# A change to a kernel

A Trainium2 kernel in raw Bass. Each change is traced through the code before it is run; then its result is given, and at the end why.

## The inputs

From the reference program:

~~~python
D_MODEL = 1024
BATCH = 1
SEQ = 2048
DEPTH = 1
A_HEADS = 4
A_DK = 128
A_DV = 128
A_QK = A_HEADS * A_DK
A_WIDTH = A_HEADS * A_DV
CHUNK = 64
B_HEADS = 8
B_KV_HEADS = 2
B_HEAD_DIM = 64
B_GROUP = B_HEADS // B_KV_HEADS
B_WIDTH = B_HEADS * B_HEAD_DIM
B_KV = B_KV_HEADS * B_HEAD_DIM
WINDOW = 128
BLOCK = 128
MIX_WIDTH = A_WIDTH + B_WIDTH
D_FF = -(-8 * D_MODEL // (3 * 256)) * 256
EPS = 1e-6
IN_SIZES = (A_QK, A_QK, A_WIDTH, A_WIDTH, B_WIDTH, B_KV, B_KV)
IN_COLS = sum(IN_SIZES)
SPLITS = tuple(int(s) for s in np.cumsum(IN_SIZES)[:-1])
kernel_name = 'hymba_hgrn2_swa_sink_alibi_block'
_drawn_inputs = setup_inputs
def setup_inputs(seed: int = 0) -> dict:
    key = jax.random.key(seed)
    ks = jax.random.split(key, 13)
    f32 = jnp.float32
    nrm = lambda k, shape, scale: jax.random.normal(k, shape, f32) * scale
    return {
        'x': jax.random.normal(ks[0], (BATCH, SEQ, D_MODEL), f32),
        'ln1_g': 1.0 + nrm(ks[1], (DEPTH, D_MODEL), 0.02),
        'w_in': nrm(ks[2], (DEPTH, D_MODEL, IN_COLS), D_MODEL ** -0.5),
        'lb_logits': nrm(ks[3], (DEPTH + 1, A_QK), 0.1),
        'hgrn_norm_g': 1.0 + nrm(ks[4], (DEPTH, A_WIDTH), 0.02),
        'attn_sinks': nrm(ks[5], (DEPTH, B_HEADS), 0.5),
        'attn_norm_g': 1.0 + nrm(ks[6], (DEPTH, B_WIDTH), 0.02),
        'w_out': nrm(ks[7], (DEPTH, MIX_WIDTH, D_MODEL), MIX_WIDTH ** -0.5),
        'ln2_g': 1.0 + nrm(ks[8], (DEPTH, D_MODEL), 0.02),
        'w_gate': nrm(ks[9], (DEPTH, D_MODEL, D_FF), D_MODEL ** -0.5),
        'w_up': nrm(ks[10], (DEPTH, D_MODEL, D_FF), D_MODEL ** -0.5),
        'w_down': nrm(ks[11], (DEPTH, D_FF, D_MODEL), D_FF ** -0.5),
        'final_g': 1.0 + nrm(ks[12], (D_MODEL,), 0.02),
    }
def setup_inputs(seed=0):
    import zlib
    import numpy as np
    out = dict(_drawn_inputs(seed))
    spreads = {}
    factors = {'lb_logits': 8.0,
     'hgrn_norm_g': 8.0,
     'attn_sinks': 3.336,
     'attn_norm_g': 4.602,
     'ln2_g': 4.975,
     'final_g': 2.888}
    for name, (base, spread) in spreads.items():
        noise = np.random.default_rng([zlib.crc32(name.encode()), seed]).standard_normal(out[name].shape)
        drawn = base * np.exp(spread * noise) if base else spread * noise
        out[name] = __import__('jax').numpy.asarray(drawn.astype(out[name].dtype))
    for name, factor in factors.items():
        out[name] = (out[name] * factor).astype(out[name].dtype)
    return out
~~~

## The kernel

This version passes the check below. Parts that the changes do not touch are left out, as marked.

~~~python
import math
from contextlib import ExitStack
import concourse.bass as bass
from concourse import mybir
F32 = mybir.dt.float32
F32R = mybir.dt.float32r
I32 = mybir.dt.int32
ALU = mybir.AluOpType
ACT = mybir.ActivationFunctionType
AX_X = mybir.AxisListType.X
P = 128
T = 512
TB = T // P
CHUNK = 64
# ... lines 15 to 17 left out
PAIRS = 4
BLOCK = 128
EPS = 1e-6
MASKED = -1e30
STEPS = PAIRS * TB
# ... lines 23 to 35 left out
SCORE, PROBS, P_TURN, PV = 2, 3, 4, 5
# ... lines 37 to 46 left out
KH = 4
LEAD = 3
CRING = 4
# ... lines 50 to 67 left out
    if slot in Q_SLOT:
# ... lines 69 to 71 left out
def head_part(slot):
    for a, first in enumerate(F_SLOT):
        if 0 <= slot - first < 4:
            return a, slot - first
# ... lines 76 to 81 stand in the diff
                  w_gate, w_up, w_down, final_g, out):
    S, D = x.shape[1], x.shape[2]
    FF = w_gate.shape[2]
# ... lines 85 to 113 left out
    with ExitStack() as ctx:
        def sem(name):
            return ctx.enter_context(nc.semaphore(name))
        def sems(name, n):
            return [sem(f"{name}{i}") for i in range(n)]
        K = 1024
        LOWER, MIDDLE, TOP = 16512, 128 * K, 229344
        ctx.enter_context(nc.sbuf_tensor("memory", [P, (TOP - LOWER) // 4], F32))
        def at(name, shape, offset, dt=F32):
            return nc.alloc_sbuf_tensor_at(name, list(shape), dt, offset=offset)
# ... lines 124 to 138 left out
        dist_at = small_at + 2 * K
        os_at = dist_at + 5 * K
        xs_at = os_at + 8 * K
        h_at = xs_at + 8 * K
        mix_at = h_at + 16 * K
        assert mix_at + 28 * 2 * K <= TOP
# ... lines 145 to 151 left out
        kk = at("kk", (P, 2, KV, T + BLOCK), kk_at, F32R)
        kst = at("kst", (P, TB, P), kst_at)
# ... lines 154 to 161 stand in the diff
        xs = [at(f"xs{i}", (P, D), xs_at + 4 * K * i) for i in range(2)]
        h_main = [at(f"h{b}", (P, D), h_at + 4 * K * b) for b in range(TB)]
        h_last = [at(f"h_last{b}", (P, D), kk_at + 4 * K * b) for b in range(TB)]
        small = [small_at]
        def sb(name, shape):
            place = small[0]
            small[0] += (4 * math.prod(shape[1:]) + 31) // 32 * 32
            assert small[0] <= dist_at
# ... lines 170 to 172 left out
        ga = sb("ga", [P, HEADS]); gb = sb("gb", [P, PAIRS])
# ... lines 174 to 183 left out
        mx = sb("mx", [P, 2]); nm = sb("nm", [P, 2, 2]); nms = sb("nms", [P, 2])
# ... lines 185 to 193 left out
        qs = [[tile(f"qs{i}{j}", 4 + 2 * i + j, dt=F32R) for j in range(2)] for i in range(2)]
        oT = [tile(f"oT{i}", 8 + i) for i in range(PAIRS)]
        pr = [tile(f"pr{i}", 12 + i) for i in range(2)]
        pr_dump = tile("pr_dump", 12, (P, D))
        pT = [tile(f"pT{i}", 14 + i) for i in range(2)]
# ... lines 199 to 256 left out
        def wait_u_stored(eng, it, j=7):
            for n in range(4):
                eng.wait_ge(s_us[n], 32 * it + 16 * ((j - n) // 4 + 1))
        M = [ctx.enter_context(nc.psum_tensor(f"M{i}", [P, T], F32)) for i in range(4)]
        X = [ctx.enter_context(nc.psum_tensor(f"X{i}", [P, T], F32)) for i in range(4)]
# ... lines 262 to 270 left out
        s_ini = sem("s_ini")
        s_ini2 = sem("s_ini2")
# ... lines 273 to 280 left out
        s_xss = sem("s_xss")
# ... lines 282 to 304 left out
        s_vals = sem("s_vals")
        s_q = sem("s_q")
# ... lines 307 to 317 stand in the diff
        s_pv = sem("s_pv")
        s_oT = sem("s_oT")
# ... lines 320 to 323 left out
        s_srr = sem("s_srr")
        s_smul = sem("s_smul")
# ... lines 326 to 332 stand in the diff
        s_tg = sem("s_tg")
        s_f = sem("s_f")
# ... lines 335 to 376 left out
        s_ring = sems("s_ring", CRING)
# ... lines 378 to 391 left out
        s_crr = sem("s_crr")
        s_fin = sem("s_fin")
# ... lines 394 to 400 stand in the diff
            if slot == K_SLOT:
                eng.wait_ge(s_k, it * 4 + 4)
            elif slot == V_SLOT:
                eng.wait_ge(s_bvT, it + 1)
            elif slot in Q_SLOT:
                eng.wait_ge(s_q, it * 2 * PAIRS + 2 * Q_SLOT.index(slot) + 2)
# ... lines 407 to 414 left out
        def row_loads(p, rr):
            return p * len(range(rr % CRING, NR, CRING)) + rr // CRING + 1
# ... lines 417 to 435 left out
        def _(sp):
# ... lines 437 to 468 left out
            def load_ffn(p, g, halves=(0, 1)):
# ... lines 470 to 476 left out
                for half in halves:
                    if p == 0 and g == 0:
                        sp.wait_ge(s_lo[half], NSB * UH)
                    rows = slice(KH * half, KH * half + KH)
# ... lines 481 to 527 left out
            def load_row(p, rr):
                q, j = divmod(rr, NJ)
                if rr >= CRING:
                    sp.wait_ge(s_row, p * NR + rr - CRING + 1)
                elif rr == 0 and p == 0:
                    wait_u_stored(sp, NSB - 1)
                elif rr == 1:
                    sp.wait_ge(s_flo, NQ * (p + 1))
                elif rr == 2:
                    sp.wait_ge(s_blk, 3 * NG * (p + 1))
                    sp.wait_ge(s_u, (NSB - 1) * TB + 2 * TB)
                elif rr == 3:
                    sp.wait_ge(s_c21[1], NJ * (p + 1))
                    sp.wait_ge(s_sst, 48 * (NJ * (p + 1) - 1))
                ring = RING[rr % CRING][2]
                combined, k, half = WEIGHT_HALF[q]
                if combined:
                    sp.wait_ge(s_ts, 16 * NJ)
                sp.dma_start(ring[:, 0, :], (t_scr if combined else w_down_k)[2 * j + k, :, half * T:(half + 1) * T]
                             ).then_inc(s_ring[rr % CRING], 16)
                done = p * NJ + (j + 1 if q == 0 else NJ)
                if q in (0, 1, 4, 6):
                    sp.wait_ge(s_ast[{0: 0, 1: 3, 4: 2, 6: 1}[q]], 16 * done)
                else:
                    sp.wait_ge(s_sst, 48 * done)
                sp.dma_start(ring[:, 1, :], a_scr[p, q, j, :, :]).then_inc(s_ring[rr % CRING], 16)
# ... lines 554 to 623 left out
            def ffn(p):
# ... lines 625 to 629 left out
                for g in range(NG):
# ... lines 631 to 646 left out
                    else:
                        last = j == NJ - 1
                        store_a(p, j, 0)
                        if last:
                            load_row(p, 0)
# ... lines 652 to 656 left out
                        if last:
                            load_row(p, 1)
                            load_row(p, 2)
# ... lines 660 to 665 stand in the diff
                    if p == 0 and g == 6:
                        store_u(NSB - 1, 2)
                        store_u(NSB - 1, 3)
            def down(p):
                pieces = {}
# ... lines 671 to 677 stand in the diff
                            if p + 1 < NPAIR:
                                load_operand(p + 1, OPERAND_NAMES[what], part)
# ... lines 680 to 719 left out
        def _(pe):
# ... lines 721 to 725 left out
            def out_product(bank, s, k, kk, b, first, last):
                rows = [w[s][:, 4 * kk:4 * kk + 4, :].rearrange("p c n -> p (c n)") for w in (whi, wlo)]
# ... lines 728 to 788 left out
            def v_values(it):
                pe.wait_ge(s_bvT, it + 1)
                pe.wait_ge(s_h, it * KD)
                for b in range(TB):
                    last = tr(X[1][:, b * P:(b + 1) * P], ivT[:, b * P:(b + 1) * P], ident[:, :])
                last.then_inc(s_vtr, 1)
            def scores(it, i):
                p, b = divmod(i, TB)
                if i == 0:
                    pe.wait_ge(s_k, it * 4 + 4)
                    pe.wait_ge(s_h, it * KD)
                if b == 0:
                    pe.wait_ge(s_q, it * 2 * PAIRS + 2 * p + 2)
                if i:
                    pe.wait_ge(s_bias, it * STEPS + i)
                for par in range(2):
                    for part in range(2):
                        last = mm(X[0][:, par * 2 * BLOCK:(par + 1) * 2 * BLOCK],
                                  qs[p % 2][par][:, b * P:(b + 1) * P],
                                  kk[:, part, p // 2, b * P:b * P + 2 * BLOCK], start=(part == 0), stop=(part == 1))
                last.then_inc(s_score, 1)
            def p_turn(it, i):
                pe.wait_ge(s_prob, it * STEPS + i + 1)
                if i:
# ... lines 813 to 819 stand in the diff
                p, b = divmod(i, TB)
                g = p // 2
                pe.wait_ge(s_pT, it * STEPS + i + 1)
                if b == 0 and p:
                    pe.wait_ge(s_oT, it * PAIRS + p)
                for par in range(2):
# ... lines 826 to 832 stand in the diff
                pe.wait_ge(s_iv, it * HEADS + a + 1)
                if a:
# ... lines 835 to 837 left out
                for b in range(TB):
                    last = tr(X[3][:, b * P:(b + 1) * P], ivT[:, b * P:(b + 1) * P], ident[:, :])
                last.then_inc(s_ivtr, 1)
            def keys(it, a):
# ... lines 842 to 847 left out
                for b in range(TB):
                    last = mm(X[2][:, b * P:(b + 1) * P], key[:, b * P:(b + 1) * P],
# ... lines 850 to 857 left out
            def update(it, a):
                pe.wait_ge(s_kz, it * HEADS + a + 1)
                pe.wait_ge(s_am, it * HEADS + a + 1)
                for b in range(TB):
                    for c in range(2):
                        rows = slice(CHUNK * c, CHUNK * c + CHUNK)
# ... lines 864 to 883 left out
            def u_turn(it, j):
# ... lines 885 to 892 left out
                else:
# ... lines 894 to 897 left out
                    else:
                        pe.wait_ge(s_bias, (it + 1) * STEPS + STEPS)
# ... lines 900 to 903 left out
            def slots(it):
                for slot in range(SLOTS):
# ... lines 906 to 914 left out
                    if a is not None:
                        head_turn(it, a)
                    a = head_at(slot, UPDATE)
                    if a is not None and slot != OUT_A:
# ... lines 919 to 921 left out
                    if slot == SWA_SUM:
                        pe.wait_ge(s_oacc, it * (PAIRS - 1) + PAIRS - 1)
                        sums(X[1], sqs[0], s_ssum)
# ... lines 925 to 940 stand in the diff
                    pe.wait_ge(s_lo[n % 2], it * UH + n // 2 + 1)
                    for b, bank in enumerate(B_BANKS):
                        if c == 0 and bank == 1:
                            pe.wait_ge(s_yb, it * PAIRS + PAIRS)
                        if c == 0 and bank == 0 and it:
                            pe.wait_ge(s_uev, it * 2 * TB)
                        for kk, k in enumerate(B_KS[c]):
                            last = out_product(X[bank][:, :], n % 2, k, kk, b, k == 0, k == KD - 1)
# ... lines 949 to 1046 left out
        def _(act):
# ... lines 1048 to 1084 left out
            def iv_turn(it, a):
# ... lines 1086 to 1088 left out
                A(iv[:, :], X[3][:, :], ACT.Copy).then_inc(s_ivt, 1)
            def key_turn(it, a):
# ... lines 1091 to 1093 left out
                A(kst[:, :, :], X[3][:, :].rearrange("p (b k) -> p b k", b=TB), ACT.Copy).then_inc(s_kz, 1)
            def output(it, a):
# ... lines 1096 to 1099 left out
                for b in range(TB):
                    tokens = slice(b * P, (b + 1) * P)
                    A(sqo[:, tokens], X[2][:, tokens], ACT.Square, accum_out=oss[:, b:b + 1]).then_inc(s_sq, 1)
# ... lines 1103 to 1105 left out
            def head_mul(it, a):
                act.wait_ge(s_ya, it * HEADS + a + 1)
                A(yhi[:, a, :], gate[a % 2][:, :], ACT.Copy).then_inc(s_yahi, 1)
            def scores(it, i):
# ... lines 1110 to 1126 stand in the diff
                    act.wait_ge(s_oT, it * PAIRS + p + 1)
                    if p >= 2:
                        act.wait_ge(s_oacc, it * (PAIRS - 1) + p - 1)
                    elif it:
                        act.wait_ge(s_hss, it * TB)
                    A(sqs[min(p, 1)][:, :], oT[p][:, :], ACT.Square).then_inc(s_osq, 1)
            def swa_hi(it, p):
                act.wait_ge(s_yb, it * PAIRS + p + 1)
                A(yhi[:, HEADS + p, :], oT[p][:, :], ACT.Copy).then_inc(s_ybhi, 1)
            def u_out(it, j):
# ... lines 1137 to 1141 left out
                else:
                    act.wait_ge(s_score, (it + 1) * STEPS + STEPS)
                    act.wait_ge(s_u, (it + 1) * TB)
                A(u_tile(it, j)[:, :], X[0 if it < NSB - 1 else 2 + j % 2][:, :], ACT.Copy).then_inc(s_uev, 1)
# ... lines 1146 to 1170 left out
            def slots(it):
                for slot in range(SLOTS):
# ... lines 1173 to 1179 left out
                    bank = M[slot % 3][:, :]
                    if slot < IN_GROUPS:
                        act.wait_ge(s_group, it * UNITS + slot + 1)
                    if slot == V_SLOT:
                        A(ivT[:, :], bank, ACT.Copy).then_inc(s_bvT, 1)
                    if slot == BV_TURN:
                        act.wait_ge(s_vtr, it + 1)
                        act.wait_ge(s_vcar, it + 1)
                        A(vals[:, 1:TB + 1, :], X[1][:, :].rearrange("p (b k) -> p b k", b=TB),
                          ACT.Copy).then_inc(s_vals, 1)
                    if slot == K_SLOT:
                        act.wait_ge(s_kcar, it + 1)
                        for g in range(KV):
                            rows = slice(64 * g, 64 * g + 64)
                            for half in (rows, slice(64 - 64 * g, 128 - 64 * g)):
                                A(kk[half, 0, g, BLOCK:BLOCK + T], bank[rows, :], ACT.Copy).then_inc(s_khi, 1)
                    if slot in Q_SLOT:
                        p = Q_SLOT.index(slot)
                        if p >= 2:
                            act.wait_ge(s_score, it * STEPS + (p - 1) * TB)
                        elif it >= 2:
                            for par in range(2):
# ... lines 1202 to 1208 stand in the diff
                        head_group(it, a, part, bank)
                    a = head_at(slot, NORM_MUL)
                    if a is not None:
# ... lines 1212 to 1214 left out
                    if slot == SWA_SUM:
                        act.wait_ge(s_ssum, it + 1)
                        A(snrm[:, :], X[1][:, 0:TB], ACT.Sqrt, scale=1.0 / (PAIRS * P),
# ... lines 1218 to 1224 stand in the diff
                        if i is not None:
                            step(it, i)
                    for offset, step in ((V_TURN, iv_turn), (OUTPUT, output), (NORM_SUM, head_sum)):
                        a = head_at(slot, offset)
                        if a is not None:
                            step(it, a)
                    if it and 0 <= slot - UT_SLOT < 2 * TB:
                        u_out(it - 1, slot - UT_SLOT)
                    if 0 <= slot - X_SCALE < 3 and it + 1 == NSB:
# ... lines 1234 to 1239 stand in the diff
                            swa_hi(it, p)
            def out_b(it):
# ... lines 1242 to 1438 left out
        def _(dve):
            V = nc.vector
            def parameters():
                dve.wait_ge(s_par, 5 * 16)
                V.tensor_tensor(f_mul[:, :], lbl[:, 0, :], lbl[:, 1, :], ALU.max).then_inc(s_ini2, 1)
                dve.wait_ge(s_ini2, 1)
                for l in range(2):
                    V.tensor_tensor(lbs[:, 2 + l, :], lbl[:, l, :], f_mul[:, :], ALU.subtract).then_inc(s_ini2, 1)
                dve.wait_ge(s_ini3, 2)
                V.tensor_tensor(f_add[:, :], lbs[:, 0, :], lbs[:, 1, :], ALU.add).then_inc(s_ini2, 1)
                dve.wait_ge(s_ini2, 4)
                V.reciprocal(f_mul[:, :], f_add[:, :]).then_inc(s_ini2, 1)
                dve.wait_ge(s_ini2, 5)
                V.tensor_tensor(lbs[:, 2, :], lbs[:, 0, :], f_mul[:, :], ALU.mult).then_inc(s_ini2, 1)
                dve.wait_ge(s_ini2, 6)
                V.tensor_scalar(f_mul[:, :], lbs[:, 2, :], -0.5, 0.5, ALU.mult, ALU.add).then_inc(s_ini2, 1)
                V.tensor_scalar(f_add[:, :], lbs[:, 2, :], 0.5, 0.5, ALU.mult, ALU.add).then_inc(s_ini2, 1)
# ... lines 1456 to 1462 stand in the diff
                V.tensor_tensor(wlo[s][:, :, :], raw[s][:, :, :], whi[s][:, :, :].bitcast(F32),
                                ALU.subtract).then_inc(s_lo[s], 1)
            def x_rn(it, b0, b1):
                n = roots_of(it, b0)
                dve.wait_ge(s_xroot, n)
                V.reciprocal(xrn[:, b0:b1], xnrm[:, b0:b1]).then_inc(s_xr, 1)
            def x_scale(it, b, x):
                dve.wait_ge(s_xr, roots_of(it, b))
                V.scalar_tensor_tensor(out=x[:, :], in0=x[:, :], scalar=xrn[:, b:b + 1], in1=g1row[:, :],
                                       op0=ALU.mult, op1=ALU.mult).then_inc(s_xn, 1)
            def x_lo(it, b):
                columns = slice(b * P, (b + 1) * P)
                for half, bank in enumerate(prep_banks(it, b)):
                    uh, ul = (u[:, 4 * half:4 * half + 4, columns] for u in (uhi, ulo))
                    dve.wait_ge(s_xuhi, it * 2 * TB + 2 * b + half + 1)
                    V.tensor_tensor(ul, bank[:, :].rearrange("p (c t) -> p c t", c=4), uh.bitcast(F32),
                                    ALU.subtract).then_inc(s_xulo, 1)
            def denominators(it, i):
# ... lines 1481 to 1514 stand in the diff
                if part == 0:
                    dve.wait_ge(s_tf, n + 1)
                    V.tensor_scalar(forget[:, :], forget[:, :], f_mul[:, a:a + 1], f_add[:, a:a + 1],
                                    ALU.mult, ALU.add).then_inc(s_f, 1)
# ... lines 1519 to 1521 left out
                    for c in range(NCH):
                        r = slice(c * CHUNK, (c + 1) * CHUNK)
                        last = V.tensor_tensor_scan(cum[w][:, r], forget[:, r], ones[:, 0:CHUNK], 1.0, ALU.mult, ALU.mult)
                    last.then_inc(s_cum, 1)
                if part == 1:
                    dve.wait_ge(s_tq, n + 1)
                    V.scalar_tensor_tensor(out=gateq[:, :], in0=gateq[:, :], scalar=1.0, in1=bank,
                                           op0=ALU.add, op1=ALU.mult).then_inc(s_qs, 1)
# ... lines 1530 to 1532 left out
                    V.scalar_tensor_tensor(out=qdec[w][:, :], in0=gateq[:, :], scalar=0.5, in1=cum[w][:, :],
                                           op0=ALU.mult, op1=ALU.mult).then_inc(s_qdec, 1)
                if part in (1, 2):
                    half = slice((part - 1) * (T // 2), part * (T // 2))
# ... lines 1537 to 1570 left out
            def head_sum(it, a):
                n = it * HEADS + a
                dve.wait_ge(s_arr, n + 1)
                V.tensor_tensor(sqo[:, :].rearrange("p (b v) -> p b v", b=TB),
                                X[2][:, :].rearrange("p (b v) -> p b v", b=TB),
                                hrnrm[:, :].rearrange("p (b o) -> p b o", o=1).broadcast_to([P, TB, P]),
                                ALU.mult).then_inc(s_y1, 1)
                if it and a == 0:
                    h_rroot(it - 1)
            def head_mul(it, a):
# ... lines 1581 to 1583 left out
                V.scalar_tensor_tensor(out=gate[a % 2][:, :], in0=X[3][:, :], scalar=ga[:, a:a + 1],
                                       in1=gate[a % 2][:, :], op0=ALU.mult, op1=ALU.mult).then_inc(s_ya, 1)
            def head_lo(it, a):
                dve.wait_ge(s_yahi, it * HEADS + a + 1)
                V.tensor_tensor(ylo[:, a, :], gate[a % 2][:, :], yhi[:, a, :].bitcast(F32),
                                ALU.subtract).then_inc(s_yalo, 1)
            def swa_mul(it, p):
                dve.wait_ge(s_osq, it * PAIRS + p + 1)
                V.scalar_tensor_tensor(out=oT[p][:, :], in0=oT[p][:, :], scalar=gb[:, p:p + 1],
                                       in1=X[1][:, :], op0=ALU.mult, op1=ALU.mult).then_inc(s_yb, 1)
            def swa_lo(it, p):
                dve.wait_ge(s_ybhi, it * PAIRS + p + 1)
                V.tensor_tensor(ylo[:, HEADS + p, :], oT[p][:, :], yhi[:, HEADS + p, :].bitcast(F32),
                                ALU.subtract).then_inc(s_yblo, 1)
            def slots(it):
                for slot in range(SLOTS):
# ... lines 1600 to 1605 stand in the diff
                        wait_unit_used(dve, it, n)
                        make_lo(it, n)
                    if mul is not None:
                        head_mul(it, mul)
                    bank = M[slot % 3][:, :]
                    if slot == K_SLOT:
                        dve.wait_ge(s_khi, it * 4 + 4)
                        for g in range(KV):
                            rows = slice(64 * g, 64 * g + 64)
                            for half in (rows, slice(64 - 64 * g, 128 - 64 * g)):
                                V.tensor_tensor(kk[half, 1, g, BLOCK:BLOCK + T], bank[rows, :],
                                                kk[rows, 0, g, BLOCK:BLOCK + T].bitcast(F32),
                                                ALU.subtract).then_inc(s_k, 1)
                    if slot in Q_SLOT:
                        p = Q_SLOT.index(slot)
# ... lines 1621 to 1635 stand in the diff
                    if mul is not None:
                        head_lo(it, mul)
                    if slot == SWA_SUM:
                        dve.wait_ge(s_sroot, it + 1)
                        V.reciprocal(srnrm[:, :], snrm[:, :]).then_inc(s_srr, 1)
                    if slot == SWA_MUL:
                        dve.wait_ge(s_smul, it + 1)
                        swa_mul(it, 0)
                    for offset, step in ((KEYS, keys), (UPDATE, update), (NORM_SUM, head_sum)):
# ... lines 1645 to 1650 stand in the diff
                            swa_mul(it, p)
                        for p in range(1, PAIRS):
# ... lines 1653 to 1668 left out
            def out_b(it):
# ... lines 1670 to 1674 left out
                def add(c):
# ... lines 1676 to 1958 left out
            def last_left(b):
                dve.wait_ge(s_croot, 2 * p + 2 + b)
                dve.wait_ge(s_fin, 2 * TB * p + TB)
                V.reciprocal(rnrm[:, b:b + 1], nrm[:, b:b + 1]).then_inc(s_crr, 1)
                dve.wait_ge(s_crr, 2 * p + 2 + b)
                left = res[1][b][:, 0:T]
                V.scalar_tensor_tensor(out=left, in0=left, scalar=rnrm[:, b:b + 1], in1=gfrow[:, 0:T],
                                       op0=ALU.mult, op1=ALU.mult).then_inc(s_fin, 1)
# ... lines 1967 to 1976 left out
        def _(pool):
# ... lines 1978 to 1981 left out
            G.affine_select(out=ident[:, :], in_=ident[:, :], compare_op=ALU.not_equal, fill=1.0, base=0,
                            pattern=[[-1, P]], channel_multiplier=1).then_inc(s_idn, 1)
            G.memset(ones[:, :], 1.0).then_inc(s_ini, 1)
            G.memset(kk[:, :, :, :].bitcast(F32), 0.0).then_inc(s_ini, 1)
            G.memset(vals[:, :, :], 0.0).then_inc(s_ini, 1)
# ... lines 1987 to 2009 stand in the diff
            def key_steps(it, a):
                n = it * HEADS + a
# ... lines 2012 to 2014 left out
                G.tensor_tensor(key[:, :], ones[:, 0:1].broadcast_to([P, T]), forget[:, :],
                                ALU.subtract).then_inc(s_key0, 1)
                pool.wait_ge(s_key0, n + 1)
                pool.wait_ge(s_inv, 2 * n + 2)
                G.tensor_tensor(key[:, :], key[:, :], cuminv[:, :], ALU.mult).then_inc(s_key, 1)
                pool.wait_ge(s_key, n + 1)
                ends = cum[a % 2][:, :].rearrange("p (c t) -> p c t", c=NCH)[:, :, CHUNK - 1:CHUNK]
                G.tensor_tensor(kstate[:, :].rearrange("p (c t) -> p c t", c=NCH),
# ... lines 2023 to 2035 stand in the diff
                    pool.wait_ge(s_oacc, it * (PAIRS - 1) + p - 1)
                G.tensor_tensor(sqs[0][:, :], sqs[0][:, :], sqs[1][:, :], ALU.add).then_inc(s_oacc, 1)
            def head_factor(it, a):
# ... lines 2039 to 2042 left out
                G.tensor_scalar(hnrm[:, :], oss[:, :], 1.0 / P, EPS, ALU.mult, ALU.add).then_inc(s_aroot, 1)
# ... lines 2044 to 2046 left out
                G.tensor_tensor(hrnrm[:, :], hnrm[:, :], power[:, 0:1].broadcast_to([P, TB]),
                                ALU.pow).then_inc(s_arr, 1)
            def carry_state(it, a):
# ... lines 2050 to 2054 left out
                copy(state[:, a, :], st[1][:, 3, :]).then_inc(s_scar, 1)
            def slots(it):
                for slot in range(SLOTS):
                    if slot == 0:
                        if it:
                            pool.wait_ge(s_score, it * STEPS)
# ... lines 2061 to 2116 left out
~~~

## The check

Each version is built for the chip and then run in the instruction-level simulator with its race detector on. The run must end, and the outputs must be finite and agree with the reference within bounds. A version can fail by a data race, a semaphore race, a deadlock, NaN or inf, wrong values, a read of memory that it has not written, or a refusal by the build. The simulator fills memory that was never written with NaN and refuses most reads of bytes that still belong to an earlier tile.

## Change 1, to the kernel above

~~~diff
--- before.py
+++ after.py
@@ -76,6 +76,8 @@
     return None, None
 def head_at(slot, offset):
     return F_SLOT.index(slot - offset) if slot - offset in F_SLOT else None
+def slope_of(p, par):
+    return 2.0 ** -(2 * p + par + 1)
 def step_at(slot, first):
     return slot - first if 0 <= slot - first < STEPS else None
 def block_program(nc, x, ln1_g, w_in, lb_logits, hgrn_norm_g, attn_sinks, attn_norm_g, w_out, ln2_g,
@@ -154,8 +156,10 @@
         state = at("state", (P, HEADS, P), state_at)
         g1row = at("g1row", (P, D), g1_at)
         gu = [at(f"gu{i}", (P, T), gu_at + 2 * K * i) for i in range(2)]
-        dist = at("dist", (P, 2 * BLOCK), dist_at)
-        dist0 = at("dist0", (P, 2 * BLOCK), dist_at + K)
+        dist = at("dist", (P, BLOCK), dist_at)
+        dist0 = at("dist0", (P, BLOCK), mix_at + 22 * K)
+        upto_row = at("upto_row", (P, BLOCK), dist_at + 512)
+        parts = at("parts", (P, 2, BLOCK), dist_at + K)
         causal = at("causal", (P, P), dist_at + 2 * K)
         vals = at("vals", (P, TB + 1, KV * 64), dist_at + 2 * K + 512)
         os_ = [at(f"os{i}", (P, D), os_at + 4 * K * i) for i in range(2)]
@@ -307,11 +311,10 @@
         s_score = sem("s_score")
         s_bias = sem("s_bias")
         s_mx = sem("s_mx")
-        s_nm = sem("s_nm")
+        s_fold = sem("s_fold")
         s_nms = sem("s_nms")
         s_exp = sem("s_exp")
         s_den = sem("s_den")
-        s_rd = sem("s_rd")
         s_prob = sem("s_prob")
         s_ptr = sem("s_ptr")
         s_pT = sem("s_pT")
@@ -326,7 +329,6 @@
         s_yb = sem("s_yb")
         s_ybhi = sem("s_ybhi")
         s_yblo = sem("s_yblo")
-        s_dist = sem("s_dist")
         s_tf = sem("s_tf")
         s_tq = sem("s_tq")
         s_iv = sem("s_iv")
@@ -394,7 +396,7 @@
         s_fin2 = sem("s_fin2")
         s_fo = sem("s_fo")
         s_ftr = sem("s_ftr")
-        INI, DST = 10, 4
+        INI, DST = 11, 10
         block = ctx.enter_context(nc.Block())
         def wait_group_read(eng, it, slot):
             a, part = head_part(slot)
@@ -660,6 +662,8 @@
                             load_row(p, 3)
                         store_s(p, j, 0)
                         store_s(p, j, 1)
+                        if last:
+                            load_row(p, CRING)
                         store_a(p, j, 2)
                         store_a(p, j, 3)
                         store_s(p, j, 2)
@@ -671,7 +675,8 @@
                 for i in range(TB * len(PIECES)):
                     pieces[4 + i * 29 // 20] = (PIECES[i // TB], i % TB)
                 for rr in range(CRING, NR):
-                    load_row(p, rr)
+                    if rr > CRING:
+                        load_row(p, rr)
                     if rr in pieces:
                         what, part = pieces[rr]
                         if what in OPERAND_NAMES:
@@ -813,7 +818,7 @@
                     pe.wait_ge(s_pT, it * STEPS + i)
                 else:
                     pe.wait_ge(s_vals, it + 1)
-                for n in range(4):
+                for n in range(2):
                     last = tr(X[1][:, n * P:(n + 1) * P], pr[i % 2][:, n * P:(n + 1) * P], ident[:, :])
                 last.then_inc(s_ptr, 1)
             def pv(it, i):
@@ -826,7 +831,7 @@
                     for kb in range(2):
                         last = mm(M[3][64 * par:64 * par + 64, b * P:(b + 1) * P],
                                   vals[:, b + kb, 64 * g:64 * g + 64],
-                                  pT[i % 2][:, (2 * par + kb) * P:(2 * par + kb + 1) * P],
+                                  pT[i % 2][:, (2 * kb + par) * P:(2 * kb + par + 1) * P],
                                   start=(kb == 0), stop=(kb == 1))
                 last.then_inc(s_pv, 1)
             def iv_turn(it, a):
@@ -925,16 +930,24 @@
                     if slot == SWA_MUL:
                         pe.wait_ge(s_srr, it + 1)
                         spread(X[1], srnrm, s_smul)
-                    for begin, step in ((SCORE, scores), (P_TURN, p_turn), (PV, pv)):
-                        i = step_at(slot, begin)
-                        if i is not None:
-                            step(it, i)
+                    i = step_at(slot, SCORE)
+                    if i is not None:
+                        scores(it, i)
+                    last_values = step_at(slot, PV) == STEPS - 1
+                    if last_values:
+                        pv(it, STEPS - 1)
                     for offset, step in ((KEYS, keys), (V_TURN, iv_turn), (UPDATE, update), (OUTPUT, output)):
                         a = head_at(slot, offset)
                         if a is not None:
                             step(it, a)
                     if it and 0 <= slot - UT_SLOT < 2 * TB:
                         u_turn(it - 1, slot - UT_SLOT)
+                    i = step_at(slot, PV)
+                    if i is not None and not last_values:
+                        pv(it, i)
+                    i = step_at(slot, P_TURN)
+                    if i is not None:
+                        p_turn(it, i)
             def out_b(it):
                 for c in range(4):
                     n = OUT_B + c
@@ -1110,17 +1123,12 @@
                 w = i % 2
                 act.wait_ge(s_nms, it * STEPS + i + 1)
                 if i:
-                    act.wait_ge(s_den, it * STEPS + i)
+                    act.wait_ge(s_den, 2 * (it * STEPS + i) - 1)
                 for par in range(2):
-                    half = pr[w][:, par * 256:(par + 1) * 256]
+                    half = pr[w][:, par * BLOCK:(par + 1) * BLOCK]
                     A(half, half, ACT.Exp, scale=0.125, bias=nm[:, w, par:par + 1],
                       accum_out=rs[:, w, par:par + 1])
                 A(es[:, :], nms[:, :], ACT.Exp).then_inc(s_exp, 1)
-            def p_turn(it, i):
-                act.wait_ge(s_ptr, it * STEPS + i + 1)
-                if i >= 2:
-                    act.wait_ge(s_pv, it * STEPS + i - 1)
-                A(pT[i % 2][:, :], X[1][:, :], ACT.Copy).then_inc(s_pT, 1)
             def pv(it, i):
                 if i % TB == TB - 1:
                     p = i // TB
@@ -1202,7 +1210,7 @@
                                 act.wait_ge(s_us[2 * p + par], 32 * (it - 1))
                         for par in range(2):
                             rows = slice(64 * par, 64 * par + 64)
-                            last = A(qs[p % 2][par][rows, :], bank[rows, :], ACT.Copy)
+                            last = A(qs[p % 2][par][rows, :], bank[rows, :], ACT.Copy, scale=0.125 / slope_of(p, par))
                         last.then_inc(s_qhi, 1)
                     a, part = head_part(slot)
                     if a is not None:
@@ -1218,7 +1226,7 @@
                           bias=epst[:, 0:1]).then_inc(s_sroot, 1)
                     if slot == SWA_MUL:
                         swa_hi(it, 0)
-                    for begin, step in ((P_TURN, p_turn), (SCORE, scores), (PV, pv)):
+                    for begin, step in ((SCORE, scores), (PV, pv)):
                         i = step_at(slot, begin)
                         if step is scores and it and 0 <= slot - H_SQUARE < TB:
                             h_square(it - 1, slot - H_SQUARE)
@@ -1234,6 +1242,7 @@
                         op_hi(0, (T1, B11, B21)[slot - X_SCALE])
                     if X_STATS - 2 <= slot < X_STATS and it + 1 < NSB:
                         b = slot - X_STATS + 2
+                        act.wait_ge(s_ptr, (it + 1) * STEPS)
                         stats(it + 1, b, x_next[b], pr_dump)
                     if slot == SWA_MUL:
                         for p in range(1, PAIRS):
@@ -1456,7 +1465,8 @@
                 V.tensor_scalar(ga[:, :], ga[:, :], 0.5, None, ALU.mult).then_inc(s_ini2, 1)
                 V.tensor_scalar(nsinks[:, :], sinks[:, :], -1.0, None, ALU.mult).then_inc(s_ini2, 1)
                 V.tensor_copy(causal[:, :].bitcast(I32), causal[:, :]).then_inc(s_ini2, 1)
-                dve.wait_ge(s_ini2, 11)
+                V.tensor_copy(parts[:, :, :].bitcast(I32), parts[:, :, :]).then_inc(s_ini2, 1)
+                dve.wait_ge(s_ini2, 12)
             def make_lo(it, n):
                 s, k = n % 2, it * UH + n // 2
                 dve.wait_ge(s_hi[s], k + 1)
@@ -1481,34 +1491,45 @@
                 w = i % 2
                 dve.wait_ge(s_exp, it * STEPS + i + 1)
                 V.tensor_tensor(den[:, :], rs[:, w, :], es[:, :], ALU.add).then_inc(s_den, 1)
-                dve.wait_ge(s_den, it * STEPS + i + 1)
+                dve.wait_ge(s_den, 2 * (it * STEPS + i) + 1)
                 if i:
                     dve.wait_ge(s_prob, it * STEPS + i)
-                V.reciprocal(rd[:, :], den[:, :]).then_inc(s_rd, 1)
+                V.reciprocal(rd[:, :], den[:, :]).then_inc(s_den, 1)
             def scores(it, i):
                 p, b = divmod(i, TB)
                 w = i % 2
                 dve.wait_ge(s_score, it * STEPS + i + 1)
                 if i >= 2:
                     dve.wait_ge(s_ptr, it * STEPS + i - 1)
-                if i == 0 and it:
-                    dve.wait_ge(s_dist, it)
-                d = dist0 if b == 0 else dist
+                d = dist0 if it == 0 and b == 0 else dist
+                both = X[0][:, :].rearrange("p (h k) -> p h k", h=2)
+                V.copy_predicated(both[:, :, 0:BLOCK],
+                                  upto_row[:, :].bitcast(I32).rearrange("p (o k) -> p o k", o=1)
+                                  .broadcast_to([P, 2, BLOCK]), both[:, :, BLOCK:2 * BLOCK]).then_inc(s_fold, 1)
+                dve.wait_ge(s_fold, it * STEPS + i + 1)
                 for par in range(2):
-                    slope = 2.0 ** -(2 * p + par + 1)
-                    half = slice(par * 256, (par + 1) * 256)
-                    last = V.scalar_tensor_tensor(out=pr[w][:, half], in0=d[:, :], scalar=8.0 * slope,
-                                                  in1=X[0][:, half], op0=ALU.mult, op1=ALU.add)
+                    last = V.tensor_tensor_reduce(pr[w][:, par * BLOCK:(par + 1) * BLOCK], both[:, par, 0:BLOCK],
+                                                  d[:, :], 8.0 * slope_of(p, par), MASKED, ALU.add, ALU.max,
+                                                  mx[:, par:par + 1])
                 last.then_inc(s_bias, 1)
                 dve.wait_ge(s_bias, it * STEPS + i + 1)
-                V.tensor_reduce(mx[:, :], pr[w][:, :].rearrange("p (h k) -> p h k", h=2), AX_X,
-                                ALU.max).then_inc(s_mx, 1)
-                dve.wait_ge(s_mx, it * STEPS + i + 1)
                 V.scalar_tensor_tensor(out=nm[:, w, :], in0=mx[:, :], scalar=-0.125,
                                        in1=nsinks[:, 2 * p:2 * p + 2], op0=ALU.mult,
-                                       op1=ALU.min).then_inc(s_nm, 1)
-                dve.wait_ge(s_nm, it * STEPS + i + 1)
+                                       op1=ALU.min).then_inc(s_mx, 1)
+                dve.wait_ge(s_mx, it * STEPS + i + 1)
                 V.tensor_tensor(nms[:, :], nm[:, w, :], sinks[:, 2 * p:2 * p + 2], ALU.add).then_inc(s_nms, 1)
+            def values_out(it, i):
+                dve.wait_ge(s_pv, it * STEPS + i + 1)
+                V.tensor_copy(oT[i // TB][:, :], M[3][:, :]).then_inc(s_oT, 1)
+            def p_parts(it, i):
+                dve.wait_ge(s_ptr, it * STEPS + i + 1)
+                if i >= 2:
+                    dve.wait_ge(s_pv, it * STEPS + i - 1)
+                V.tensor_tensor(pT[i % 2][:, :].rearrange("p (k h q) -> p k h q", k=2, h=2).bitcast(I32),
+                                X[1][:, 0:2 * P].rearrange("p (o h q) -> p o h q", o=1, h=2).bitcast(I32)
+                                .broadcast_to([P, 2, 2, P]),
+                                parts[:, :, :].rearrange("p k (o q) -> p k o q", o=1).bitcast(I32)
+                                .broadcast_to([P, 2, 2, P]), ALU.bitwise_and).then_inc(s_pT, 1)
             def head_group(it, a, part, bank):
                 n = it * HEADS + a
                 w = a % 2
@@ -1600,6 +1621,9 @@
                     i = step_at(slot, PROBS)
                     if i is not None:
                         denominators(it, i)
+                    i = step_at(slot, PV)
+                    if i is not None:
+                        p_parts(it, i)
                     mul = head_at(slot, NORM_MUL)
                     n = unit_made_at(slot)
                     if n is not None:
@@ -1621,15 +1645,16 @@
                         dve.wait_ge(s_qhi, it * PAIRS + p + 1)
                         for par in range(2):
                             rows, others = slice(64 * par, 64 * par + 64), slice(64 - 64 * par, 128 - 64 * par)
-                            V.tensor_tensor(qs[p % 2][par][others, :], bank[rows, :],
-                                            qs[p % 2][par][rows, :].bitcast(F32), ALU.subtract).then_inc(s_q, 1)
+                            V.scalar_tensor_tensor(out=qs[p % 2][par][others, :], in0=bank[rows, :],
+                                                   scalar=0.125 / slope_of(p, par),
+                                                   in1=qs[p % 2][par][rows, :].bitcast(F32),
+                                                   op0=ALU.mult, op1=ALU.subtract).then_inc(s_q, 1)
                     i = step_at(slot, SCORE)
                     if i is not None:
                         scores(it, i)
                     i = step_at(slot, PV)
-                    if i is not None and i % TB == TB - 1:
-                        dve.wait_ge(s_pv, it * STEPS + i + 1)
-                        V.tensor_copy(oT[i // TB][:, :], M[3][:, :]).then_inc(s_oT, 1)
+                    if i == STEPS - 1:
+                        values_out(it, i)
                     a, part = head_part(slot)
                     if a is not None:
                         head_group(it, a, part, bank)
@@ -1645,6 +1670,9 @@
                         a = head_at(slot, offset)
                         if a is not None:
                             step(it, a)
+                    i = step_at(slot, PV)
+                    if i is not None and i % TB == TB - 1 and i < STEPS - 1:
+                        values_out(it, i)
                     if slot == SWA_MUL:
                         swa_lo(it, 0)
                         for p in range(1, PAIRS):
@@ -1987,23 +2015,36 @@
             G.memset(power[:, :], -0.5).then_inc(s_ini, 1)
             G.memset(state[:, :, :], 0.0).then_inc(s_ini, 1)
             G.memset(causal[:, :], -1.0).then_inc(s_ini, 1)
-            G.iota(dist[:, :].bitcast(I32), [[1, 2 * BLOCK]], base=-BLOCK, channel_multiplier=-1).then_inc(s_ini, 1)
+            G.iota(dist0[:, :].bitcast(I32), [[1, BLOCK]], base=0, channel_multiplier=-1).then_inc(s_ini, 1)
             pool.wait_ge(s_ini, 7)
             G.affine_select(out=causal[:, :], in_=causal[:, :], compare_op=ALU.is_ge, fill=0.0, base=0,
                             pattern=[[1, P]], channel_multiplier=-1).then_inc(s_ini, 1)
-            G.tensor_copy(dist0[:, :], dist[:, :].bitcast(I32)).then_inc(s_ini, 1)
+            G.tensor_copy(dist[:, :], dist0[:, :].bitcast(I32)).then_inc(s_ini, 1)
             pool.wait_ge(s_ini, 9)
             G.memset(causal[0:CHUNK, CHUNK:P], 0.0).then_inc(s_ini, 1)
-            G.affine_select(out=dist0[:, :], in_=dist0[:, :], compare_op=ALU.is_ge, fill=MASKED, base=BLOCK,
-                            pattern=[[-1, 2 * BLOCK]], channel_multiplier=1).then_inc(s_ini, 1)
-            pool.wait_ge(s_ini, INI + 1)
-            G.affine_select(out=dist[:, :], in_=dist0[:, :], compare_op=ALU.is_ge, fill=MASKED, base=-1,
-                            pattern=[[1, 2 * BLOCK]], channel_multiplier=-1).then_inc(s_ini, 1)
+            G.iota(upto_row[:, :].bitcast(I32), [[1, BLOCK]], base=-BLOCK, channel_multiplier=-1).then_inc(s_ini, 1)
+            pool.wait_ge(s_ini, 11)
+            G.affine_select(out=dist0[:, :], in_=dist[:, :], compare_op=ALU.is_ge, fill=0.0, base=0,
+                            pattern=[[-1, BLOCK]], channel_multiplier=1).then_inc(s_ini, 1)
+            G.tensor_copy(parts[:, 1, :], upto_row[:, :].bitcast(I32)).then_inc(s_ini, 1)
             pool.wait_ge(s_ini, INI + 2)
-            G.tensor_copy(dist0[:, BLOCK:2 * BLOCK], dist[:, BLOCK:2 * BLOCK]).then_inc(s_ini, 1)
-            G.memset(dist0[:, 0:BLOCK], MASKED).then_inc(s_ini, 1)
+            G.affine_select(out=parts[:, 1, :], in_=parts[:, 1, :], compare_op=ALU.is_ge, fill=0.0, base=-1,
+                            pattern=[[1, BLOCK]], channel_multiplier=-1).then_inc(s_ini, 1)
+            pool.wait_ge(s_ini, INI + 3)
+            G.tensor_tensor(dist[:, :], dist0[:, :], parts[:, 1, :], ALU.add).then_inc(s_ini, 1)
             pool.wait_ge(s_ini, INI + 4)
-            pool.wait_ge(s_ini, 10)
+            G.memset(upto_row[:, :], -1.0).then_inc(s_ini, 1)
+            G.memset(parts[:, :, :], -1.0).then_inc(s_ini, 1)
+            G.affine_select(out=dist0[:, :], in_=dist[:, :], compare_op=ALU.is_ge, fill=MASKED, base=0,
+                            pattern=[[-1, BLOCK]], channel_multiplier=1).then_inc(s_ini, 1)
+            pool.wait_ge(s_ini, INI + 7)
+            G.affine_select(out=upto_row[:, :], in_=upto_row[:, :], compare_op=ALU.is_ge, fill=0.0, base=0,
+                            pattern=[[-1, BLOCK]], channel_multiplier=1).then_inc(s_ini, 1)
+            G.affine_select(out=parts[:, 0, :], in_=parts[:, 0, :], compare_op=ALU.is_ge, fill=0.0, base=-1,
+                            pattern=[[-1, BLOCK]], channel_multiplier=1).then_inc(s_ini, 1)
+            G.affine_select(out=parts[:, 1, :], in_=parts[:, 1, :], compare_op=ALU.is_ge, fill=0.0, base=0,
+                            pattern=[[1, BLOCK]], channel_multiplier=-1).then_inc(s_ini, 1)
+            pool.wait_ge(s_ini, INI + 10)
             def copy(out, in_):
                 return G.tensor_tensor(out, in_, ones[:, 0:1].broadcast_to(list(in_.shape)), ALU.mult)
             keys_all = kk[:, :, :, :].rearrange("p r g t -> p (r g) t")
@@ -2023,13 +2064,10 @@
                                 key[:, :].rearrange("p (c t) -> p c t", c=NCH),
                                 ends.broadcast_to([P, NCH, CHUNK]), ALU.mult).then_inc(s_kst, 1)
             def normalise(it, i):
-                pool.wait_ge(s_rd, it * STEPS + i + 1)
-                halves = pr[i % 2][:, :].rearrange("p (h k) -> p h k", h=2)
+                pool.wait_ge(s_den, 2 * (it * STEPS + i) + 2)
+                halves = pr[i % 2][:, 0:2 * BLOCK].rearrange("p (h k) -> p h k", h=2)
                 G.tensor_tensor(halves, halves, rd[:, :].rearrange("p (h o) -> p h o", o=1)
-                                .broadcast_to([P, 2, 2 * BLOCK]), ALU.mult).then_inc(s_prob, 1)
-                if i == (PAIRS - 1) * TB + 1:
-                    pool.wait_ge(s_bias, it * STEPS + i)
-                    copy(dist0[:, :], dist[:, :]).then_inc(s_dist, 1)
+                                .broadcast_to([P, 2, BLOCK]), ALU.mult).then_inc(s_prob, 1)
             def add_squares(it, p):
                 pool.wait_ge(s_osq, it * PAIRS + p + 1)
                 if p >= 2:
~~~

### Trace

1. The hunks in order.
   - `slope_of(p, par)` is added.
   - `dist` and `dist0` shrink to (P,128). `dist0` moves to `mix_at + 22 * K`; `upto_row` and `parts` are new.
   - `s_nm`, `s_rd`, `s_dist` go; `s_fold` is new. `INI, DST = 11, 10`.
   - SP issues `load_row(p, CRING)` at the end of `ffn`, and `down` skips it.
   - PE `p_turn` makes two transposes; `pv` indexes `pT` by `2 * kb + par`; the slot order changes.
   - ACT loses `p_turn`; Exp runs on 128-wide halves; q copies gain a scale; `stats` gains an `s_ptr` wait.
   - DVE converts `parts`, counts `s_den` by two, folds X[0], uses `tensor_tensor_reduce`, and gains `p_parts` and `values_out`.
   - Pool rebuilds the tables and normalises 256 columns.

2. Bytes. `dist` takes dist_at+0..512, `upto_row` 512..1024, `parts` 1024..2048, and `causal` still starts at 2048. `dist0` takes 512 bytes at mix_at+22K. With 2 KiB tiles that is tile 11, `oT[3]`. Does `oT[3]` overwrite it early? DVE reads `dist0` only for it=0 at i=0,4,8,12. `oT[3]` is first written by `values_out(0,15)` on DVE, after the i=12 reads were waited for through `s_bias`. Later iterations use `dist`. Whether something else uses tile 11 during start-up stands in omitted lines.

3. Pool table counts. ones 1, kk 2, vals 3, power 4, state 5, causal 6, iota 7; wait 7. Causal select 8, copy to `dist` 9; wait 9. Causal memset 10, `upto_row` iota 11; wait 11. `dist0` select 12, `parts` copy 13; wait 13. Select 14; wait 14. Add 15; wait 15. Two memsets and a select make 18; wait 18. Three selects make 21 = INI+10. Every read in this chain follows a full wait, and INI+DST is 21.

4. Table values, with row q and column k. `dist` is k-q for k<=q and k-q-128 otherwise. These are the distances of the current and previous block: a window of 128 leaves previous key k valid exactly for k>q. `dist0` masks k>q. `upto_row` is -1.0, a nonzero word, where k<=q. In `parts`, the partition is the key and the column the query: part 0 keeps key>q, part 1 keeps key<=q. All agree.

5. Does DVE convert `parts` before Pool finishes? `parameters` shows no `s_ini` wait, although the `causal` conversion beside it also needs Pool's result. That wait must stand before the call, in omitted lines. DST was raised to cover the new total. `s_ini2` counts 1, 3, 4, 5, 6, 8, 9, 10, 11, 12, matching `wait_ge(s_ini2, 12)`. If the omitted wait is INI+DST the access is ordered; printed lines show nothing to the contrary.

6. Fold. `copy_predicated` has one PSUM data input, an SBUF mask and a 4-byte PSUM output, which the Trainium skill's PSUM page allows. It copies columns 128..255 of each half over 0..127 where k<=q. The reduce waits `s_fold` to it*16+i+1, one increment per step. PE rewrites X[0] only after `s_bias`, incremented by the second reduce. The bank is never shared by two engines at once.

7. Scale. q is multiplied by 0.125/slope, a power of two, in both the high part and the remainder. The reduce then gives (qk/(8·slope) + dist)·8·slope = qk + 8·slope·dist, as before, if the scale argument applies to the sum; `8.0 * slope_of` in that position fits that reading. A masked entry is at most about -3e28, and Exp makes it zero. Row 0 keeps k=0, so the maximum is finite.

8. Small buffers. `mx` is read by the `nm` instruction, which increments `s_mx`; DVE waits for that before going on. `s_den` rises by two per step: the sum gives 2n+1, the reciprocal 2n+2. ACT at i waits 2(n)-1, the sum of i-1; for i=1 that is 1, for i=15 it is 29 in the first pass. Pool waits 2n+2. `rd` is rewritten only after `s_prob`. Each count matches.

9. Probabilities. `pr` columns 0..255 hold two heads. `p_turn` transposes n=0,1 into X[1][:, 0:256]. `p_parts` broadcasts each over k and ANDs with integer masks, giving layout (k,h,q); `pv` reads block 2·kb+par, the same layout. Each operand has three free dimensions, and only one input is PSUM. `parts` was converted to int32 -1 or 0, so bits pass unchanged or become 0.0.

10. Reuse. `p_parts(i)` waits `s_ptr` i+1 and, for i>=2, `s_pv` i-1, so `pT[i%2]` is free. At i=0 of a later pass DVE has already waited for all 16 `s_pv` in `values_out(15)`. PE `p_turn(i)` waits `s_pT` i, so X[1] is free. `pv(15)` waits `s_pT` before `sums(X[1])` can follow. DVE overwrites `pr[w]` only after `s_ptr` for i-2.

11. Does the removed ACT `p_turn` drop a guard for `pr_dump`, over both `pr` tiles? The new `wait_ge(s_ptr, (it + 1) * STEPS)` replaces it before `stats`. It could block only if that slot came before p_turn(15) at slot 19; the old code would then have overwritten live `pr` as well.

12. Slot order as a deadlock. At slot 5+i PE runs scores(i+3), head work, pv(i), p_turn(i+1). DVE `p_parts(i)` needs p_turn(i) of the slot before, and its s_score comes early in PE's slot. ACT `pv` at i=3,7,11 waits `s_oT`, now produced at the end of DVE's slot. A cycle would arise if DVE head work awaited ACT work behind that wait in the same slot. The offsets OUTPUT and NORM_SUM that decide this are omitted; i=15 keeps the earlier position on both PE and DVE. PE `pv(4p)` waits `s_oT` p from the previous slot, so M[3] is safe.

13. SP. `load_row(p, 4)` waits `s_row` p*NR+1, while `store_a` 2,3 and `store_s` 2,3 remain behind it. Row 0 was loaded after `store_a(p,j,0)` and rows 1 to 3 are already issued, so PE can consume row 0. No printed wait of that consumption needs the remaining stores. The ring order is unchanged, and `rr > CRING` prevents a second load.

14. No printed line yields a certain fault. The riskiest accesses are the `parts` conversion, resting on a start-up wait out of sight, and the later `s_oT`. The new `pT` write itself closes on `dve.wait_ge(s_pv, it * STEPS + i - 1)`. The forecast is a pass, with a deadlock or a start-up race as the remaining risk.

Verdict before the run: it passes the check (chance of passing: 73 in 100).

### Result

The version passed the check.

## Why change 1 passed

A near version failed with a data race:

~~~text
RaceCondition: Single-core race (core 0)
WRITE(pr_dump_135) without proper synchronization with prior op READ(pr1_134) which is PE instruction #845, but this WRITE is only synchronized with PE instructions through #840.
Prior Instruction I-3114 :  PE Matmult wait:S[s_pT]>=15 out=[dt.float32@X1_set:[[512, 128], [1, 128]]] in=[dt.float32@ident_83_set:[[128, 128], [1, 128]], dt.float32@pr1_134_set:[[512, 128], [1, 128]]] start_tensor_calc=True stop_tensor_calc=True is_transpose=True tile_size=(128, 128) tile_position=(0, 0) 
[cut]
~~~

From that version to this one:

~~~diff
--- before.py
+++ after.py
@@ -1243,4 +1243,5 @@
                     if X_STATS - 2 <= slot < X_STATS and it + 1 < NSB:
                         b = slot - X_STATS + 2
+                        act.wait_ge(s_ptr, (it + 1) * STEPS)
                         stats(it + 1, b, x_next[b], pr_dump)
                     if slot == SWA_MUL:
~~~

The easiest break was the ACT write of `pr_dump`. `pr_dump = tile("pr_dump", 12, (P, D))` spans 4 KiB per partition, so it covers tiles 12 and 13, which are `pr0` and `pr1`. In the passing kernel ACT itself ran `p_turn`, whose `act.wait_ge(s_ptr, it * STEPS + i + 1)` showed ACT that PE had finished reading `pr`. The change moves the copy out of X[1] to `p_parts` on DVE and deletes the ACT `p_turn`, so that wait goes with it.

The new line `act.wait_ge(s_ptr, (it + 1) * STEPS)` before `stats(it + 1, b, x_next[b], pr_dump)` puts it back. `p_turn` on PE increments `s_ptr` on its last transpose, so for it=0 the value 16 means that `p_turn(0, 15)` has completed.

The near version lacks only that line. Its message names the PE Matmult with `wait:S[s_pT]>=15` reading `pr1`: that is i=15, and 15 % 2 = 1. The `pr_dump` write was ordered with PE only through #840, while the read is #845. The rule comes from the message: a write must be synchronized with the prior read by the other engine. The simulator pass settles nothing for the chip.

The trace in hindsight. Step 11 decided it: it saw that the ACT `p_turn` had guarded both `pr` tiles, and that the new `s_ptr` wait replaces the guard. The near run confirms this.

Step 6 gives only part of the reason in "PE rewrites X[0] only after `s_bias`": the wait in `scores` stands under `if i:`, so at i=0 that function waits `s_k`, `s_h` and `s_q` instead. At i=0 of a later pass the earlier folds are ordered through the last `p_turn` of the pass before, whose `s_prob` wait follows `s_bias` by way of `s_nms`, `s_exp` and `s_den`. What orders the other users of X[0] lies partly in left-out lines.

Step 13 is false in "`store_s` 2,3 remain behind it": after the new load the code prints `store_a` 2 and 3 and `store_s(p, j, 2)`, and the next line is `if p == 0 and g == 6:`, so there is no fourth `store_s`. The argument about row 0 does not depend on it.

Step 5 rested on an unseen `s_ini` wait, step 11 on the unseen X_STATS, step 12 on the omitted head offsets, and step 13 on the unseen consumer of row 0 and the unseen NJ. The pass settles these for the simulator: no start-up race on `parts`, no cycle through `s_oT` or the `s_ptr` wait, and no stall at `load_row(p, CRING)`.

To carry over. When a copy moves to another engine, list the waits that leave with it and check every later write by the old engine into buffers those waits guarded, under aliases such as `pr_dump` over `pr0` and `pr1` too.
